# A change to a kernel

A Trainium2 kernel in raw Bass. Each change is traced through the code before it is run; then its result is given, and at the end why.

## The inputs

From the reference program:

~~~python
D_MODEL = 1024
BATCH = 1
SEQ = 256
DEPTH = 1
D_PLE = 256
RWKV_WIDTH = D_MODEL // 2
RWKV_HEAD = 64
RWKV_HEADS = RWKV_WIDTH // RWKV_HEAD
DECAY_LORA = 64
AAA_LORA = 64
GATE_LORA = 128
GN_EPS = RWKV_HEAD * 1e-5
DIFF_WIDTH = D_MODEL // 2
DIFF_HEADS = 4
DIFF_HEAD_DIM = DIFF_WIDTH // DIFF_HEADS // 2
SUBLN_EPS = 1e-5
Q_BLOCK = 128
D_FF = 4 * D_MODEL
NORM_EPS = 1e-6
RWKV_COLS = 3 * RWKV_WIDTH + DECAY_LORA + AAA_LORA + GATE_LORA
ATTN_COLS = 3 * DIFF_WIDTH
GATE_COLS = 2 * D_MODEL
IN_COLS = RWKV_COLS + ATTN_COLS + GATE_COLS
DEPTH_2 = 2
HEAD_DIM = 64
N_HEADS = D_MODEL // HEAD_DIM
D_MIX = N_HEADS * HEAD_DIM
H_A = N_HEADS // 2
H_B = N_HEADS - H_A
H_C = N_HEADS // 2
H_D = N_HEADS - H_C
D_FF_2 = 256 * ((8 * D_MODEL + 3 * 256 - 1) // (3 * 256))
FFN_RES_WEIGHT = 0.5
MOBA_BLOCK = 256
MOBA_TOPK = 3
MOBA_Q_BLOCK = 64
DILATED_BRANCHES = ((128, 1), (512, 4), (2048, 16))
ROPE_THETA = 10000.0
RMS_EPS = 1e-6
N_EVEN = (DEPTH_2 + 1) // 2
def setup_inputs(seed=0):
    out = dict(first_inputs(seed))
    for name, value in second_inputs(seed + 1).items():
        if name != "x":
            out[name + "_2"] = value
    return out
def setup_inputs(seed=0):
    import zlib
    import numpy as np
    out = dict(_drawn_inputs(seed))
    spreads = {}
    factors = {'rwkv_w2': 8.0,
     'rwkv_a0': 3.825,
     'rwkv_a2': 4.428,
     'rwkv_k_k': 7.146,
     'rwkv_k_a': 3.362,
     'rwkv_lnx_w': 3.559,
     'rwkv_lnx_b': 8.0,
     'lam_k1': 2.771,
     'lam_k2': 4.343,
     'norm_ple_g': 8.0,
     'norm_ffn1_2': 4.858,
     'norm_mix_2': 3.583,
     'g_q_b_2': 8.0,
     'g_k_b_2': 8.0,
     'b_f_2': 3.969,
     'g_q_c_2': 8.0,
     'g_k_c_2': 22.07,
     'g_q_d_2': 24.315,
     'g_k_d_2': 23.197,
     'norm_ffn2_2': 5.701}
    for name, (base, spread) in spreads.items():
        noise = np.random.default_rng([zlib.crc32(name.encode()), seed]).standard_normal(out[name].shape)
        drawn = base * np.exp(spread * noise) if base else spread * noise
        out[name] = jnp.asarray(drawn.astype(out[name].dtype))
    for name, factor in factors.items():
        out[name] = (out[name] * factor).astype(out[name].dtype)
    return out
~~~

## The kernel

This version passes the check below. Parts that the changes do not touch are left out, as marked.

~~~python
import math
from contextlib import ExitStack
import numpy as np
import concourse.bass as bass
from concourse import mybir
F = mybir.dt.float32
R = mybir.dt.float32r
ALU = mybir.AluOpType
ACT = mybir.ActivationFunctionType
AX = mybir.AxisListType
S = 256
D = 1024
EPS = 1e-6
BIG = -1.0e30
GAMMA = math.exp(-0.5)
LN_SHIFT = 30.0 * math.log(2.0)
LOWEST = -3.0e38
NRAW = 3
NSPL = 3
PIECE = 2048
FINE = 2
PAIRS = 4
CHUNK = 64
PART_AT = {"Q0": 0, "Q1": 512, "K0": 1024, "K1": 1536, "V0": 2048, "V1": 2560}
PARTS = (("Q1", "Q0", "K0", "K1", "V0", "V1"), ("Q1", "K1", "Q0", "V1", "K0", "V0"))
# ... lines 26 to 31 stand in the diff
    plan = []
    def cols(name, layer, kt, c0, n, w):
        for c in range(c0, c0 + n, w):
            plan.append((name, layer, 0, kt, c, w))
    def deep(name, layer, kt, c0, w=1024):
        per = PIECE // w
        for k in range(0, kt, per):
            plan.append((name, layer, k, per, c0, w))
    def into_x(name, layer, kt, turn=0):
        for k in range(turn, turn + kt - 4, 2):
            plan.append((name, layer, k % kt, 2, 0, 1024))
        for c in (0, 512):
            plan.append((name, layer, (turn + kt - 4) % kt, 4, c, 512))
    for c in RWKV_ORDER:
        cols("w_in", 0, 8, c, 256, 256)
    cols("w_in", 0, 8, 1792, 1024, 256)
    deep("w_in", 0, 8, 2816, 512)
    for c in range(3328, 5376, 512):
        deep("w_in", 0, 8, c, 512)
    cols("w_proj_b", 0, 4, 0, 1024, 512)
    cols("w_proj_a", 0, 4, 0, 1024, 512)
    into_x("w_out", 0, 8)
    cols("w_ff1", 0, 8, 0, 4096, 256)
    into_x("w_ff2", 0, 32)
    deep("w_ple", 0, 2, 0)
    for c in (0, 512):
        deep("w_ple_gate", 0, 8, c, 512)
    def ffn(n, layer):
        for c in range(0, 2816, 256):
            cols(f"ffn{n}_w_gate_2", layer, 8, c, 256, 256)
            cols(f"ffn{n}_w_up_2", layer, 8, c, 256, 256)
        into_x(f"ffn{n}_w_down_2", layer, 22)
    for layer in range(2):
        ffn(1, layer)
        for part in PARTS[layer]:
            name, c = ("w_in_ab_2", "w_in_cd_2")[layer], PART_AT[part]
            if layer == 0 and part in ("Q0", "K0"):
                cols(name, 0, 8, c, 512, 256)
            else:
                deep(name, 0, 8, c, 512)
        into_x("w_out_2", layer, 8, 4 * layer)
        ffn(2, layer)
    return plan
COLS = [("norm_mix_g", 8), ("rwkv_mu", 14), ("rwkv_w0", 4), ("rwkv_a0", 4), ("rwkv_k_k", 4), ("rwkv_k_a", 4),
        ("rwkv_r_k", 4), ("rwkv_lnx_w", 4), ("rwkv_lnx_b", 4), ("diff_subln_g", 1), ("norm_mlp_g", 8),
        ("norm_ple_g", 8), ("norm_ffn1_2", 16), ("norm_mix_2", 16), ("norm_ffn2_2", 16), ("final_norm_g", 8)]
def col_at():
    at, n = {}, 0
    for name, w in COLS:
        at[name] = n
        n += w
    return at, n
CONSTS = [("ident", 128), ("ones128", 128), ("eps", 8), ("over", 64), ("incl", 64), ("dgt", 64), ("dgn", 64), ("ofn", 64),
          ("eye", 64), ("fresh", 256), ("bones", 128),
          ("strict", 128), ("ntri", 128), ("nones", 128), ("caus", 384), ("dil", 384), ("ndist", 384), ("sel", 8),
          ("cos", 128), ("sin", 128)]
def const_at():
    at, n = {}, 0
    for name, w in CONSTS:
        at[name] = (n, w)
        n += w
    return at, n
def constants():
    at, n = const_at()
    c = np.zeros((128, n), np.float32)
    def put(name, a):
        o, w = at[name]
        c[:a.shape[0], o:o + w] = a.reshape(a.shape[0], w)
    p = np.arange(128)
    put("ident", np.eye(128))
    t, n = p[:, None] % 64, np.arange(64)[None, :]
    same = t // 16 == n // 16
    put("strict", p[:, None] < p[None, :])
    put("over", t < n)
    put("incl", t <= n)
    put("dgt", (t < n) & same)
    put("dgn", (t > n) & same)
    put("ofn", (t > n) & ~same)
    put("eye", t == n)
    put("fresh", np.tile(n + 0 * t > 0, (1, 4)))
# ... lines 112 to 135 left out
    at, n = {}, 0
    for name, w in SMALL:
        at[name] = (n, w)
# ... lines 139 to 150 left out
        self.at = {}
# ... lines 152 to 163 left out
def program(nc, ws, xin, pin, colsin, constin, smallin, rowin, out):
# ... lines 165 to 168 left out
    with ExitStack() as ctx:
# ... lines 170 to 404 left out
        due = {"pe": 0.0, "act": 0.0, "dve": 0.0}
# ... lines 406 to 413 left out
        def emit(kind, **fields):
            for eng in [k for k in fields if k in due]:
                cur[0] = max(cur[0], due[eng]) + fields.pop(eng)
                due[eng] = cur[0]
# ... lines 418 to 430 left out
        def split(i):
            while i not in lo_due:
                yield None
        def room(n):
            while len(idle_banks) < n:
# ... lines 436 to 467 left out
        def emit_wanted():
            while hi_next() and not weaving[0]:
                split_hi()
            while lo_next() and not weaving[0]:
                split_lo()
        def hi_track():
            while True:
                while not hi_next():
# ... lines 476 to 478 left out
        def lo_track():
            while True:
                while not lo_next():
# ... lines 482 to 632 left out
        def rows_into_x(name, layer, kts, src, needs, evac, nm, have=None, turn=0):
            def known(kt):
                while not have(kt):
# ... lines 636 to 787 left out
                emit("n_diag", dve=0.6, v=self.rstd, low=h_lo.n)
            def rows(self):
                sl = take()
                emit("n_rows", pe=0.5, dve=0.45, slot=sl, v_diag=self.at_diag)
                give(sl)
                self.done = True
            def h_needs(self, k, b=None):
                return (h_lo.sem, self.v[1 if b is None else b, k // 4])
        class FinalNorm(Norm):
            def __init__(self, gname):
                Norm.__init__(self, gname)
                f = CA["final_norm_g"]
                emit("f_gain", a=self.g, b=cols[:, f:f + 8], v=fin_v.add(), v_a=fin_a.add())
                self.v_row = fin_a.n
                self.g = st[:, 150:158]
            def stat(self, b, h):
                self.squares.append(x_squared.add())
                emit("f_stat", b=b, h=h, x=xt[b, h], v=x_squared.n)
            def gain(self, b, h):
                emit("f_sum", b=b, h=h, sq=self.squares[2 * h + b], row=self.v_row, v=fin_v.add())
            def follow(self, b, h, n, j):
                if (h, n) == (0, 0):
                    emit_hi(j)
                    emit_lo(j)
                elif (b, h) == (0, 0):
                    self.stat(0, 0)
                    self.gain(0, 0)
                elif (b, h, n) == (1, 0, 1):
                    emit_hi(j)
                    emit_lo(j)
                    self.stat(1, 0)
                    self.gain(1, 0)
                elif (b, h, n) == (1, 1, 0):
                    emit_hi(j)
                    self.part(0, 0)
                    self.part(1, 0)
                    emit_lo(j)
                    self.low(0, 0)
                    self.low(1, 0)
                elif (b, h) == (1, 1):
                    self.last_piece = j
            def finish(self):
                def a():
                    self.stat(0, 1)
                    self.stat(1, 1)
                    self.part(0, 1)
                def b():
                    self.part(1, 1)
                    self.low(0, 1)
                    self.low(1, 1)
                    self.gain(0, 1)
                    self.gain(1, 1)
                    self.roots()
                    emit_hi(self.last_piece)
                    self.diag()
                def c():
                    self.rows()
                    emit_lo(self.last_piece)
                return [a, b] + [nothing] * 4 + [c]
            def roots(self):
                self.rstd = rstd_ready.add()
                self.scale = emit("f_roots", sq=self.squares[-1], sums=fin_v.n, y1=fin_p.add(), v=self.rstd)["y1"]
                factors.add()
            def move(self):
                s = emit("f_move", y1=self.scale, x=[fin_v.add() for b in range(2)])
                for b in range(2):
                    xt[b, 0] = xt[b, 1] = (fin_v.sem, s["x"][b])
        def x_add(factor):
            def evac(sl, b, h):
                emit("x_add", dve=0.7, slot=sl, b=b, h=h, factor=factor[b], at=factors.n, x=xt[b, h])
                xt[b, h] = (free[sl.b], sl.n)
            return evac
        def straight(gen):
            cur[0] = 0.0
            for _ in gen:
                cur[0] = 0.0
        def weave(tracks, fill, pool=(), depth=0):
            pool = list(pool)
            live = []
            weaving[0] = True
# ... lines 868 to 875 stand in the diff
            begin(lo_track(), serves=True)
            for g in tracks:
                gen, lead = g if isinstance(g, tuple) else (g, 0.0)
                begin(gen, lead=lead)
            for g in fill:
                begin(g, True)
            dry = 0
            while pool or not all(x["serves"] for x in live):
                while pool and sum(x["pooled"] for x in live) < depth:
                    begin(pool.pop(0), pooled=True)
                ready = [x for x in live if not x["stuck"]]
                if not ready:
                    dry += 1
                    assert dry < 40, "the tracks wait for each other"
                    for x in live:
                        x["stuck"] = False
# ... lines 892 to 901 stand in the diff
                        x["t"] = cur[0]
                    for y in live:
                        if y["stuck"]:
                            y["t"] = max(y["t"], at)
                            y["stuck"] = False
                x["t"] = max(x["t"], besides)
                if x["eng"] == "end":
                    live.remove(x)
                elif x["eng"] is None:
                    x["eng"] = "pe"
                    x["stuck"] = len(script) == n
            weaving[0] = False
            emit_wanted()
        for j in range(NRAW):
            emit("raw", j=j)
        emit("table")
        nm = Norm("norm_mix_g", table=False)
        nm.part(0, 0)
        nm.part(1, 0)
        nm.low(0, 0)
        nm.low(1, 0)
        emit("first_hi")
        nm.part(0, 1)
        nm.part(1, 1)
        emit_hi(0)
        nm.low(0, 1)
        nm.low(1, 1)
        emit("first_lo")
        emit_lo(0)
        emit_hi(1)
        nm.stat(0, 0)
        nm.stat(1, 0)
        emit_lo(1)
        nm.stat(0, 1)
        nm.stat(1, 1)
        nm.root()
        nm.diag()
        emit_hi(2)
        emit_lo(2)
        emit("shift_prep")
        state = {}
        def have(n):
            while c_ready.n < n:
                yield None
        def rwkv_decays():
            yield from have(1)
            yield "act"
            rwkv_a.mark("lora_in")
            emit("lora_in", act=3.4)
            lora = []
            for c2 in range(2):
                yield "pe"
                yield from room(2)
                bw, ba = take(), take()
                emit("lora", pe=1.06, c2=c2, bw=bw, ba=ba)
                lora.append((bw, ba))
            for c2, (bw, ba) in enumerate(lora):
                yield "act"
                emit("lora_out", act=1.45, c2=c2, bw=bw, ba=ba)
                give(bw)
                give(ba)
            yield "dve"
            rwkv_v.mark("mid")
            emit("scan", dve=4.13, lora=[ba for _, ba in lora])
            yield "act"
            rwkv_a.mark("emid")
            emit("mid_exp", act=1.5)
            state["table"], state["ba"] = True, lora[-1][1]
            yield "dve"
            rwkv_v.mark("cc", "cx")
            emit("decay", dve=2.39)
            yield "act"
            rwkv_a.mark("ep", "xp", "in")
            emit("decay_exp", act=2.85)
            state["decays"] = True
        def rwkv_keys():
            yield from have(3)
            yield "act"
            rwkv_k.mark("sq0", "sq1", "kk0")
            emit("kk", act=3.2)
# ... lines 982 to 992 left out
            while "table" not in state:
# ... lines 994 to 1006 left out
            while "decays" not in state:
# ... lines 1008 to 1057 left out
        def rwkv_block(blk):
            while "ab" not in state:
# ... lines 1060 to 1074 left out
            def prods(*jobs, meet=None):
# ... lines 1076 to 1079 left out
                for n, (dst, l, r, plus, over) in enumerate(jobs):
                    if meet and blk == 1:
                        while ("met", meet, n) not in state:
                            yield None
                        sl, at = state["met", meet, n]
                    elif meet:
                        while ("parts", meet, 1) not in state:
# ... lines 1087 to 1134 left out
            while ("al", 1) not in state:
# ... lines 1136 to 1151 left out
            emit("fold", pe=0.6, slots=sls, blk=blk, at=at_[3], at_5=at_[5])
# ... lines 1153 to 1156 left out
            state["fold", blk] = sls[1]
# ... lines 1158 to 1160 left out
        def rwkv_chain():
            old = None
            for blk in range(2):
                while ("mats", blk) not in state:
                    yield None
                at_ = state["mats", blk]
                for q in range(2):
                    w = state["own", blk]
                    if old:
# ... lines 1170 to 1172 left out
                        emit("from_state", pe=0.65, slots=sls, blk=blk, q=q, n=2 * blk + q, old=old,
                             fold=state["fold", blk])
# ... lines 1175 to 1190 left out
        def rwkv_out(blk):
            while ("solved", blk) not in state:
# ... lines 1193 to 1244 left out
        def gates():
            while ("gn_root", 1) not in state or "d_root" not in state or ("gB", 1) not in state:
# ... lines 1247 to 1254 left out
        def diff():
            while "vd" not in state or "bonus" not in state:
# ... lines 1257 to 1275 left out
                exp_v = diff_a.n
                yield "dve"
                emit("d_mix", dve=1.77, exps=exp_v, v=diff_v.add())
                mix_v = diff_v.n
                yield "pe"
                yield from room(1)
                turn = take()
                emit("d_turn", pe=0.34, slot=turn, w=mix_v)
                yield "act"
                emit("d_turned", act=0.5, slot=turn)
                give(turn)
                yield "pe"
                yield from room(1)
                pv = take()
                emit("d_pv", pe=0.8, slot=pv, h=h, turn=turn)
                yield "dve"
                emit("d_pv_out", dve=0.45, act=0.4, slot=pv, v=diff_v.add())
                give(pv)
                yield "pe"
                yield from room(1)
                sl = take()
                emit("d_ss", pe=0.5, slot=sl, pv=pv)
                yield "act"
                emit("d_root", act=0.9, slot=sl, v=diff_a.add())
                if h == 3:
                    state["d_root"] = True
                give(sl)
                rs_v = diff_a.n
                yield "dve"
                emit("d_scale", dve=0.75, rs=rs_v, v=diff_v.add())
                o_v = diff_v.n
                yield "act"
                emit("d_hi", act=0.4, h=h, v=o_v, v_hi=diff_a.add())
                hi_v = diff_a.n
                yield "dve"
                emit("d_lo", dve=0.36, h=h, v_hi=hi_v, v=diff_v.add())
                state["ob_v"] = diff_v.n
            state["ob"] = pv
        to_shift = []
        early = []
        def shifts():
            for n in range(len(RWKV_ORDER)):
                while len(to_shift) <= n:
                    yield None
                p, c, sl, at = to_shift[n]
                yield "dve", at
                emit("shift", dve=0.55, slot=sl, c=c, i=p % 2)
                give(sl)
                yield "act"
                emit("shift_old", act=0.83, slot=sl, c=c, i=p % 2, v=c_part.add())
                yield "dve"
                emit("shift_add", dve=0.7, c=c, i=p % 2, v_part=c_part.n, v=c_ready.add())
        def mixers_fill(nm):
            for p, c in enumerate(RWKV_ORDER):
                def shift(sl, c, nxt, p=p):
                    early.append((p, c, sl, cur[0]))
                    if p == 1:
                        nm.rows()
                    if p:
                        to_shift.extend(early)
                        early.clear()
                    if nxt:
                        emit_lo(nxt)
                    return True
                if p == 0:
                    yield from first_piece(c, nm.h_needs, shift)
                else:
                    yield from cols_piece("w_in", 0, c, "h", nm.h_needs, shift)
            def dq(sl, c, nxt):
                emit("dqk", dve=0.7, slot=sl, n=(c - 1792) // 128)
                if nxt:
                    emit_lo(nxt)
                state["dk"] = sl
            for c in range(1792, 2816, 256):
                yield from cols_piece("w_in", 0, c, "h", nm.h_needs, dq)
            def vd(sl, b, h):
                emit("d_v", act=0.7, slot=sl, b=b, rstd=nm.rstd)
                state["dv"] = sl
            yield from rows_mat("w_in", 0, 8, 2816, 512, "h", nm.h_needs, vd)
            state["vd"] = True
# ... lines 1356 to 1366 stand in the diff
            yield "pe"
            while "ob" not in state or "gates" not in state:
                yield None
            def pb(half):
                def evac(sl, b, h):
                    emit("pb", dve=0.7, slot=sl, b=b, half=half, sig=state["sig", "B", half])
                return evac
            for half in range(2):
                if half:
                    yield "pe"
                    while "oa" not in state:
                        yield None
                yield from rows_mat("w_proj_b", 0, 4, 512 * half, 512, "ob", lambda k, b: (diff_v.sem, state["ob_v"]),
                                    pb(half))
        weave([shifts(), rwkv_decays(), rwkv_keys(), (rwkv_chain(), LEAD), (rwkv_block(0), LEAD), (rwkv_block(1), LEAD),
               (rwkv_out(0), LEAD), (rwkv_out(1), LEAD), (diff(), LEAD + 2.0), gates()],
              [mixers_fill(nm)])
        m_at = {}
        merged = {}
        def pa(half):
            def evac(sl, b, h):
                emit("pa", slot=sl, b=b, half=half, sig=state["sig", "A", half], v=merge_v.add())
                merged[half, b] = merge_v.n
            return evac
        def m_turn(half, b):
            sl = take()
            emit("m_turn", slot=sl, b=b, half=half, v=merged[half, b], v_hi=merge_a.add())
            give(sl)
            m_at[half, b] = (free[sl.b], sl.n)
        def oa_needs(k, b):
            return (rwkv_v.sem, max(rwkv_v.at["oal0"], rwkv_v.at["oal1"]))
        straight(rows_mat("w_proj_a", 0, 4, 0, 512, "oa", oa_needs, pa(0)))
        m_turn(0, 0)
        spread(rows_mat("w_proj_a", 0, 4, 512, 512, "oa", oa_needs, pa(1)), [lambda: m_turn(0, 1)], 4)
        m_turn(1, 0)
        for b in range(2):
            for h in range(2):
                xt[b, h] = (x_in[b][h], 32)
        nm = Norm("norm_mlp_g", table=False)
        def last_turn():
            m_turn(1, 1)
            emit("x_again", last=m_at[1, 1])
        spread(rows_into_x("w_out", 0, 8, "m", lambda k, b: m_at[k // 4, b], x_add((1.0, 1.0)), nm), [last_turn], 4)
        emit("tail_in", x=xt[0, 0])
        f_at = {}
        r_at = {}
        def relu_half(sl, c, u):
            r_at[c, u] = second_half("relu", sl, c, u, f_at.get(c // 128 - 4))
        def relu(sl, c, nxt, other):
            n = c // 128
            emit("relu", slot=sl, other=other, n=n, halves=(r_at[c, 0], r_at[c, 1]), v_r=ff_v.add(), v_hi=ff_a.add(), v=ff_v.add())
            f_at[n] = f_at[n + 1] = ff_v.n
            if nxt:
                emit_lo(nxt)
        spread(wide_two([("w_ff1", 0, 0, relu_half, relu), ("w_ff1", 0, 256, relu_half, relu)], nm.h_needs), nm.finish())
        for c in range(512, 4096, 256):
            straight(wide_runs("w_ff1", 0, c, nm.h_needs, relu_half, relu))
        emit("p_split", v_hi=ple_a.add(), v=ple_v.add())
        p_v = ple_v.n
        plo_at = {}
        def ple(sl, b, h):
            emit("ple", slot=sl, b=b, h=h)
            plo_at[b, h] = sl
        nm = Norm("norm_ple_g", table=False)
        straight(rows_into_x("w_ff2", 0, 32, "s", lambda k, b: (ff_v.sem, f_at[k]), x_add(by_square), nm))
        spread(rows_mat("w_ple", 0, 2, 0, 1024, "p", lambda k, b: (ple_v.sem, p_v), ple), nm.finish(False))
        def ple_gate(sl, b, h):
            emit("ple_gate", slot=sl, b=b, h=h, rstd=gate_nm.rstd, plo=plo_at[b, h], x=xt[b, h], v=ple_v.add())
            xt[b, h] = (ple_v.sem, ple_v.n)
        gate_nm = nm
        nm = FinalNorm("norm_ffn1_2")
        straight(rows_by_half("w_ple_gate", 0, "h", gate_nm.h_needs, ple_gate, nm))
        def swiglu(n, layer, nm, nxt_nm):
            at_ = {}
            sig = {}
            halves = {}
            def gate_half(sl, c, u):
                halves["gate", c, u] = second_half("gate", sl, c, u, at_.get(c // 128 - 4))
            def up_half(sl, c, u):
                halves["up", c, u] = second_half("up", sl, c, u, at_.get(c // 128 - 4))
# ... lines 1447 to 1468 left out
        def attention(layer, nm, nxt_nm):
# ... lines 1470 to 1474 left out
            def finish():
                yield "pe", due["pe"] + 1.2
                nm.part(1, 1)
                nm.stat(1, 1)
                squared = due["act"]
# ... lines 1480 to 1512 left out
            def norms(j, count):
                for n in range(j, count, 2):
                    while len(todo) <= n or nm.rstd is None:
# ... lines 1516 to 1531 left out
            def forget():
# ... lines 1533 to 1538 left out
                while not nm.done:
# ... lines 1540 to 1572 left out
            def projections():
                for part in PARTS[layer]:
                    if part[0] == "V":
                        yield from rows_mat(wn, 0, 8, PART_AT[part], 512, "h", nm.h_needs, vv(int(part[1])))
                    elif layer == 0 and part[1] == "0":
                        while not nm.done:
# ... lines 1579 to 1586 left out
            def sticks(m):
# ... lines 1588 to 1600 left out
                while state.get(("sticks", e)) == "busy":
                    yield None
                before, state["sticks", e] = state.get(("sticks", e)), "busy"
# ... lines 1604 to 1650 left out
            def heads(m):
                n = (m + 4 * layer) % 8
                while n >= PAIRS and n - PAIRS not in over:
                    yield None
                while m not in q_at or m not in k_at or (layer == 1 and m < 4 and "forget" not in state):
# ... lines 1656 to 1658 left out
                while m // 4 not in v_at:
# ... lines 1660 to 1686 left out
        def tensor_program(e):
# ... lines 1688 to 1704 left out
            for s in script:
# ... lines 1706 to 1931 left out
                elif kind == "from_state":
# ... lines 1933 to 1935 left out
                    read_out(s["fold"])
# ... lines 1937 to 1949 left out
                elif kind == "fold":
# ... lines 1951 to 2130 left out
        def scalar_program(e):
# ... lines 2132 to 2143 left out
            for s in script:
# ... lines 2145 to 2318 left out
                elif kind == "gate_sig":
                    part = {"A": gA, "B": gB}[s["g"]][:, :, 512 * s["half"]:512 * s["half"] + 512]
# ... lines 2321 to 2332 left out
                    e.copy(half_to[s["to"]][s["j"]][:, s["u"], :], b2(sl)[:, 1, :]).then_inc(half_a.sem, 1)
# ... lines 2334 to 2430 left out
        def vector_program(e):
# ... lines 2432 to 2466 left out
            for s in script:
# ... lines 2468 to 2520 left out
                    e.wait_ge(factors.sem, s["at"])
# ... lines 2522 to 2749 left out
                elif kind == "gate_in":
# ... lines 2751 to 2753 left out
                    e.tensor_scalar({"A": gA, "B": gB}[s["g"]][:, b, o], banks[sl.b][:, :], rstd[b], None,
# ... lines 2755 to 3086 left out
~~~

## The check

Each version is built for the chip and then run in the instruction-level simulator with its race detector on. The run must end, and the outputs must be finite and agree with the reference within bounds. A version can fail by a data race, a semaphore race, a deadlock, NaN or inf, wrong values, a read of memory that it has not written, or a refusal by the build. The simulator fills memory that was never written with NaN and refuses most reads of bytes that still belong to an earlier tile.

## Change 1, to the kernel above

~~~diff
--- before.py
+++ after.py
@@ -26,6 +26,8 @@
 HANDOVER = 0.2
 LEAD = 10.0
 ROOT = 3.0
+ALONE = 1.4
+SWITCH = 0.1
 RWKV_ORDER = (1536, 512, 768, 0, 256, 1024, 1280)
 LN_EXP = "natural_log_exp_and_others"
 def stream_plan():
@@ -868,8 +870,15 @@
             def begin(gen, filler=False, pooled=False, serves=False, lead=0.0):
                 live.append({"gen": gen, "eng": "pe", "t": due["pe"], "fill": filler, "pooled": pooled, "serves": serves,
                              "lead": lead, "stuck": False})
+            streamed = [False]
             def when(x):
-                return max(due[x["eng"]], x["t"]) + (0.01 if x["fill"] else 0.0)
+                at = max(due[x["eng"]], x["t"])
+                if x["fill"]:
+                    return at + (0.01 if streamed[0] else SWITCH)
+                if x["eng"] == "pe" and streamed[0]:
+                    there = sum(y["eng"] == "pe" and not y["fill"] and not y["stuck"] and y["t"] <= due["pe"] for y in live)
+                    return at if there > 1 else max(due["pe"], x["t"] + ALONE)
+                return at
             def turn(x):
                 return (when(x), x["t"] - x["lead"])
             begin(hi_track(), serves=True)
@@ -892,10 +901,13 @@
                     continue
                 x = min(ready, key=turn)
                 n = len(script)
-                at = when(x)
+                at = max(due[x["eng"]], x["t"])
+                busy = due["pe"]
                 cur[0] = 0.0 if x["fill"] else x["t"]
                 told = next(x["gen"], "end")
                 x["eng"], besides = told if isinstance(told, tuple) else (told, 0.0)
+                if due["pe"] > busy:
+                    streamed[0] = x["fill"]
                 if len(script) > n:
                     dry = 0
                     if not x["fill"]:
@@ -1356,11 +1368,12 @@
             def gate_in(g, half):
                 def evac(sl, b, h):
                     emit("gate_in", dve=0.7, slot=sl, g=g, b=b, half=half, rstd=nm.rstd)
-                    state["g" + g, half] = sl
+                    if b:
+                        state["g" + g, half] = sl
                 return evac
             for g, c in (("A", 3328), ("B", 4352)):
                 yield "pe"
-                while g == "B" and ("fold", 1) not in state:
+                while g == "B" and (("fold", 0) not in state or ("fold", 1) not in state):
                     yield None
                 for half in range(2):
                     yield from rows_mat("w_in", 0, 8, c + 512 * half, 512, "h", nm.h_needs, gate_in(g, half))
~~~

### Trace

1. The diff, hunk by hunk.
- Hunk 1: constants `ALONE = 1.4` and `SWITCH = 0.1`.
- Hunk 2: `when(x)` in `weave` now depends on a flag `streamed`. It touches the order of `script`, and through it bank hand-out (`take`/`give`) and semaphore counts.
- Hunk 3: `at` is computed without the filler offset; `streamed[0]` is set after a step that advanced `due["pe"]`.
- Hunk 4: `state["g"+g, half]` is set only for `b` = 1. The B gates now wait on `("fold", 0)` as well as `("fold", 1)`. It touches `gA`, `gB` and the `gates()` start condition.
No `emit` call is added or removed. Only the emission order changes, and through it bank hand-out and semaphore counts.

2. Does the new Python run? `streamed` is defined before `when` and inside `weave`, so it is fresh per call. `y["eng"]` can be "pe", "act", "dve" or briefly "end"/None. The lines `if x["eng"] == "end": live.remove(x)` and `elif x["eng"] is None: x["eng"] = "pe"` resolve both before the next `min`. So `due[x["eng"]]` always has a key when `at` is formed. `x["fill"]` is a bool. No build error arises here.

3. The selection rule by hand, with `due["pe"] = P`.
- Filler after a filler PE step: key `max(P, t) + 0.01`, as before.
- Filler after a track PE step: key `+ 0.1`.
- A PE track after a filler step, alone: key `max(P, t + 1.4)`. With t = P − 2 the key is P and the track beats the filler at P + 0.01. With t = P − 0.5 the key is P + 0.9 and the filler goes first.
- With two or more PE tracks ready (`there > 1`): key `at`, unchanged.
The effect is that `mixers_fill` runs further ahead of the tracks than before, by up to 1.4 time units per switch.

4. Can a track starve? Each filler PE step raises P. Once P ≥ t + 1.4 the track's key is P, below the filler's. A filler that yields None without emitting becomes `stuck` through `x["stuck"] = len(script) == n` and leaves `ready`. A stuck generator polled for a state key emits nothing, so `due["pe"] > busy` is false and the flag keeps its value. The `dry < 40` assertion counts only rounds in which nothing at all is ready, and the keys do not alter readiness. A larger key delays a track but never blocks it.

5. `hi_track` and `lo_track` start with `"eng": "pe"` and are not fillers, so they can count in `there` and can be delayed by `ALONE`. The filler depends on them through `split(i)`: `while i not in lo_due: yield None`. If the split is not yet emitted, the filler waits until the serving track has emitted it. A consumer therefore cannot be emitted before its split on this path.

6. The `at` change: the old `at = when(x)` fed `y["t"] = max(y["t"], at)` for stuck tracks. The new `at` drops the offsets, so `ALONE` does not leak into the clocks. It is an estimate only; no semaphore value derives from `t`.

7. PSUM banks. A filler further ahead asks for banks earlier. Most printed tracks guard with `yield from room(1)` or `room(2)` before `take()`, and `room` loops `while len(idle_banks) < n`. One held slot: `shift` for p = 0 parks its slot in `early` until p = 1, then `shifts()` gives it by `give(sl)`. That track yields `"dve", at`, so it is not delayed by the PE rule. Readers of a bank take their counts from the slot (`xt[b, h] = (free[sl.b], sl.n)`), which follows the script order at build time. The bodies of `take`, `cols_piece` and `rows_mat` are left out.

8. Hunk 4a. The condition in `gates()` includes `("gB", 1) not in state`. Before the change the key appeared at the first evacuation of half 1, when `b` = 0 was emitted. `gate_sig` works on `{"A": gA, "B": gB}[s["g"]][:, :, 512*half : +512]`, that is both `b` blocks. `gate_in` writes `[:, b, o]` on VectorE. Under the old rule `gates()` could start between the b = 0 and b = 1 evacuations if `gn_root` and `d_root` were already set, and wait on the b = 0 slot only. Under the new rule the key holds the b = 1 slot, so the ScalarE read is emitted after both writes are in the script. With `SEQ` = 256 and two blocks, `b` takes 0 and 1, so `if b:` fires once per half and all four keys (gA,0), (gA,1), (gB,0), (gB,1) get set. At the time `("gB", 1)` appears the other three exist, since the loop runs A before B and half 0 before half 1. The b = 0 write precedes the b = 1 write if `rows_mat` evacuates in order of `b`; the Trainium skill, "PSUM — Partial Sum Buffer", states that the VectorE queue is strict FIFO. The old code's final stored value was also the last evacuated slot.

9. Hunk 4b. `state["fold", blk] = sls[1]` is set by `rwkv_block(blk)` after `emit("fold", ...)`. The B gate apparently overwrites memory that the folds use or that steps emitted before them use. Can the added wait on `("fold", 0)` form a cycle? Block 0's printed waits are `"ab"`, `("parts", meet, 1)` and `("al", 1)`, all from the RWKV tracks, none from the B gates. `rwkv_chain` needs `("fold", blk)` for both blocks anyway. Block 1 waits on `("met", meet, n)` set by block 0, so the two advance together, and either may reach its fold first. The wait adds an ordering and removes none. The semaphore waits in the `gate_in` handler (lines 2751 to 2753) are left out, so what it waits on at run time cannot be read.

10. Other weaves: `attention` uses the same `weave` with its own fillers. Its printed guards (`"forget" not in state`, `m not in q_at`, `"busy"` on `sticks`, `n - PAIRS not in over`) are state-based and hold under any pick order. Marks such as `rwkv_v.mark(...)` are taken at emission, so counts follow the new order. The `shift` double buffer `i=p % 2` belongs to one track, whose internal order is fixed.

11. Weighing. No printed line shows a fault that is certain. The change reorders the script, and the two state edits tighten the conditions that release `gates()` and the B gates. The riskiest access seems to be the `gate_in` write into `gB`, held back in the script until both folds are emitted; next is the `gate_sig` read, closed by `if b:`. A residual risk is an unguarded buffer reuse in the left-out lines, which could show as a data race. The forecast is a pass.

Verdict before the run: it passes the check (chance of passing: 77 in 100).

### Result

The version passed the check. It also gave the right result on a Trainium2 chip.

## Why change 1 passed

A near version read memory that it had not written, or went out of bounds:

~~~text
RuntimeError: Attempt to read data for sbuf tensor a40_106 (id: 63) accessed memory that's potentially conflicting with
  - a1_67 (line 230, 
~~~

From that version to this one:

~~~diff
--- before.py
+++ after.py
@@ -1369,5 +1369,6 @@
                 def evac(sl, b, h):
                     emit("gate_in", dve=0.7, slot=sl, g=g, b=b, half=half, rstd=nm.rstd)
-                    state["g" + g, half] = sl
+                    if b:
+                        state["g" + g, half] = sl
                 return evac
             for g, c in (("A", 3328), ("B", 4352)):
~~~

The new `when(x)` only reorders `script`, so safety rests on the semaphore waits of each step and on the state keys that hold each consumer back until the slot or count it waits on is the right one. The weakest one is the key that releases `gates()`: `("gB", 1) not in state`.

`gate_in` writes one block, `{"A": gA, "B": gB}[s["g"]][:, b, o]`. `gate_sig` forms its operand over both blocks, `[:, :, 512 * s["half"]:512 * s["half"] + 512]`. The rule comes from the code: `gate_sig` waits on the one slot stored, so the key that releases `gates()` is safe under any pick order only if it is set after the last write it stands for has been emitted. `if b:` keeps that rule by storing the `b` = 1 slot.

The near version lacks only that line. There `("gB", 1)` appears at the first evacuation, so `gate_sig` can be emitted before the other block's `gate_in`. It then reads bytes that still belong to an earlier tile. This fits the message, where the read of `a40_106` conflicts with `a1_67`. Those names are likely `gB` and an earlier RWKV buffer; the message does not say.

The unconditional store also stood in the earlier passing kernel. It was protected there only by pick order: likely the old `when` emitted both evacuations before `gates()` reached that half. No run shown here drops the `("fold", 0)` wait.

The trace in hindsight. Step 8 decided it: it set the one-block `gate_in` write against the two-block `gate_sig` read and closed the gap with `if b:`. One sentence of step 7 is false: `shifts()` does not escape the PE rule by yielding `"dve", at`. `begin` starts it with `"eng": "pe"`, and each `yield None` while it waits for `to_shift` sets `x["eng"] = "pe"` again, so `ALONE` can delay the step that picks up the next slot. 

Steps resting on left-out lines or a guess:
- Step 7: `take`, `cols_piece` and `rows_mat`.
- Step 8: the order of `b` in `rows_mat`.
- Step 9: "apparently overwrites memory that the folds use", and block 0's waits.
- Steps 5 and 10: the calls of `split`, and the `weave` call that serves `attention`.

Step 11 ranked the fold wait as the riskiest access; no run shows that, while the near run shows `if b:` is needed. The pass settles the doubts about a cycle on `("fold", 0)` and about unguarded reuse in this schedule.

To carry over. When a change reorders a build-time emission schedule, check each state key that releases a consumer: where the consumer waits on the one slot that the key holds, that slot must be the one of the last write the consumer's operand covers, not of the first block of a multi-block evacuation.
